# A change to a kernel

A Trainium2 kernel in raw Bass. Each change is traced through the code before it is run; then its result is given, and at the end why.

## The inputs

From the reference program:

~~~python
D_MODEL = 1024
BATCH = 1
SEQ = 1024
DEPTH = 2
QBLOCK = 128
WINDOW = 128
EPS = 1e-6
ROPE_THETA = 10000.0
MLA_HEADS = D_MODEL // 128
MLA_Q_RANK = D_MODEL // 4
MLA_KV_RANK = D_MODEL // 8
MLA_NOPE = 64
MLA_ROPE = 32
MLA_V = 64
SWA_HEADS = D_MODEL // 128
SWA_KV_HEADS = SWA_HEADS // 4
SWA_HEAD_DIM = 64
FOX_HEADS = D_MODEL // 64
FOX_HEAD_DIM = 64
FOX_WIDTH = FOX_HEADS * FOX_HEAD_DIM
FORGET_BIAS_INIT = 2.0
EVEN_WIDTH = MLA_HEADS * MLA_V + SWA_HEADS * SWA_HEAD_DIM
EVEN_SPLITS = (MLA_Q_RANK, MLA_KV_RANK, MLA_ROPE, SWA_HEADS * SWA_HEAD_DIM,
               SWA_KV_HEADS * SWA_HEAD_DIM, SWA_KV_HEADS * SWA_HEAD_DIM, EVEN_WIDTH)
ODD_SPLITS = (FOX_WIDTH, FOX_WIDTH, FOX_WIDTH, FOX_HEADS, FOX_WIDTH)
N_EVEN = (DEPTH + 1) // 2
N_ODD = DEPTH // 2
DEPTH_2 = 1
MIX_WIDTH = D_MODEL
MLSTM_WIDTH = D_MODEL // 2
MLSTM_HEADS = 4
MLSTM_HEAD_DIM = MLSTM_WIDTH // MLSTM_HEADS
CHUNK = 64
CONV_WIDTH = 4
POOL_WIDTH = MIX_WIDTH - MLSTM_WIDTH
MEM_LEN = 256
def setup_inputs(seed=0):
    out = dict(first_inputs(seed))
    for name, value in second_inputs(seed + 1).items():
        if name != "x":
            out[name + "_2"] = value
    return out
def setup_inputs(seed=0):
    import zlib
    import numpy as np
    out = dict(_drawn_inputs(seed))
    spreads = {}
    factors = {'e_g_in': 3.056,
     'e_g_q_a': 8.0,
     'e_g_kv_a': 8.0,
     'e_sinks': 36.514,
     'b_i_2': 64.0,
     'head_norm_g_2': 4.912,
     'router_bias_2': 2.912,
     'ln_moe_b_2': 2.853,
     'o_g_in': 8.0,
     'o_b_f': 5.364,
     'pool_scale_2': 3.677}
    for name, (base, spread) in spreads.items():
        noise = np.random.default_rng([zlib.crc32(name.encode()), seed]).standard_normal(out[name].shape)
        drawn = base * np.exp(spread * noise) if base else spread * noise
        out[name] = __import__('jax').numpy.asarray(drawn.astype(out[name].dtype))
    for name, factor in factors.items():
        out[name] = (out[name] * factor).astype(out[name].dtype)
    return out
~~~

## The kernel

This version passes the check below. Parts that the changes do not touch are left out, as marked.

~~~python
from contextlib import ExitStack
import concourse.bass as bass
from concourse import mybir
F32 = mybir.dt.float32
BF16 = mybir.dt.bfloat16
I32 = mybir.dt.int32
U32 = mybir.dt.uint32
ALU = mybir.AluOpType
ACT = mybir.ActivationFunctionType
AXX = mybir.AxisListType.X
MUL, ADD, SUB, MAX, MIN = ALU.mult, ALU.add, ALU.subtract, ALU.max, ALU.min
S = 1024
D = 1024
NT = 8
# ... lines 15 to 42 left out
KW = 256
class Event:
    def __init__(self, sem, base=0):
        self.sem, self.base, self.n = sem, base, 0
# ... lines 47 to 60 left out
    def wait_ge(self, event, value):
        if value > self.seen.get(id(event), 0):
            self.eng.wait_ge(event.sem, event.base + value)
            self.seen[id(event)] = value
class Chain:
    def __init__(self, eng, sem):
        self.eng, self.sem, self.n = eng, sem, 0
# ... lines 68 to 72 left out
def program(nc, x, positions, e_g_in, e_w_in, e_g_q_a, e_w_q_up, e_g_kv_a, e_w_kv_up, e_sinks, e_w_out,
# ... lines 74 to 78 left out
    with ctx:
        def event(name):
            return Event(ctx.enter_context(nc.semaphore(name)))
        vec, act, pe, pool, sync = nc.vector, nc.scalar, nc.tensor, nc.gpsimd, nc.sync
        A = ctx.enter_context(nc.sbuf_tensor("arena", [128, 52920], F32))
        PS = ctx.enter_context(nc.psum_tensor("banks", [128, 4096], F32))
# ... lines 85 to 102 left out
        OT = area(32 * KW).rearrange("p (k s) -> p k s", k=8)
        WR = [area(16 * KW) for _ in range(4)]
        X0 = top[0]
        XB = [area(4 * KW) for _ in range(3)]
# ... lines 107 to 113 left out
        def bank(b, n=1):
            return PS[:, 512 * b:512 * (b + n)]
        def cols(buf, t):
            return buf[:, :, 128 * t:128 * t + 128]
        def tiled(buf, k):
            return buf.rearrange("p (k c) -> p k c", k=k)
# ... lines 120 to 159 left out
        V = Waits(vec)
        C = Waits(act)
        P = Waits(pe)
        G = Waits(pool)
        Y = Waits(sync)
        vs = Chain(vec, c_v.sem)
# ... lines 166 to 198 left out
        CQT, CKVT, KPT = OT[:, 6:8, :], OT[:, 5, :], OT[0:32, 4, :]
# ... lines 200 to 275 left out
        def turn_tile(src, n, b4=4, b5=5):
            for half in range(2):
                view = bank(b4 if half == 0 else b5)
                for j in range(4):
                    k = 4 * half + j
                    m = tr(view[:, 128 * j:128 * j + 128], src[:, 128 * k:128 * k + 128])
                m.then_inc(n.sem, 1)
# ... lines 283 to 291 left out
        def pe_entry():
            P.wait_ge(d_c, 16)
            P.wait_ge(const_done, 3)
            for i in range(NT + 2):
                if i < NT:
# ... lines 297 to 299 left out
                    turn_tile(XN[i % 2], x_turned)
# ... lines 301 to 323 left out
        def act_entry():
# ... lines 325 to 327 left out
            for i in range(NT + 2):
# ... lines 329 to 336 left out
                if i < NT:
                    C.wait_ge(x_turned, 2 * i + 1)
                    act.activation(HT[:, 0:4, 128 * i:128 * i + 128], tiled(bank(4), 4), ACT.Copy).then_inc(ht_a.sem, 1)
# ... lines 340 to 347 left out
        def dve_entry():
# ... lines 349 to 353 left out
            for i in range(NT + 3):
# ... lines 355 to 366 left out
                if i >= 3:
# ... lines 368 to 370 left out
                    vec.tensor_copy(OT[:, 6:8, 128 * t:128 * t + 128], tiled(tb[:, 0:256], 2))
# ... lines 372 to 434 left out
        def act_queries():
            meet(C, entry_over)
            for i in range(NT + 1):
                if i < NT:
# ... lines 439 to 441 left out
                    for n in range(2):
                        act.activation(qt[:, 384 * n:384 * n + 384], sb[:, 512 * n:512 * n + 384], ACT.Copy, scale=MSC)
                    act.activation(VM[:, i, :], gb, ACT.Copy, scale=0.5).then_inc(v_out.sem, 1)
                if i >= 1:
                    t = i - 1
                    C.wait_ge(q_turned, 2 * t + 1)
                    act.activation(QT8[0:96, 0:4, 128 * t:128 * t + 128], tiled(bank(4)[0:96, :], 4),
                                   ACT.Copy).then_inc(qt_a.sem, 1)
# ... lines 450 to 553 left out
        def act_attention(st, PT, filler):
            for s in range(st.n + 4):
# ... lines 556 to 564 left out
                if 1 <= s <= st.n:
                    i = s - 1
                    t = i % 16 // 2
                    for c in range(1 + t // 4):
                        if st.turn["p", i, c] % 2:
# ... lines 570 to 572 left out
                            act.activation(PT[i % 2][:, 512 * c:512 * c + w], bank(5)[:, 0:w],
                                           ACT.Copy).then_inc(pt_a.sem, 1)
                i = s - 3
                if 0 <= i < st.n and i % 2 and st.turn["o", i] % 2:
                    t = i % 16 // 2
                    st.turned(C, ("o", i))
                    act.activation(OT[:, i // 16, 128 * t:128 * t + 128], bank(5)[:, 0:128],
                                   ACT.Copy).then_inc(pt_a.sem, 1)
        def dve_attention(st, PT, gate, gate_ready, filler):
            for s in range(st.n + 4):
# ... lines 583 to 587 left out
                if 1 <= s <= st.n:
# ... lines 589 to 591 left out
                    vs(vec.reciprocal(at8[i % 6][:, 2:3], at8[i % 6][:, 1:2]))
# ... lines 593 to 611 left out
                if 0 <= i < st.n and i % 2 and st.turn["o", i] % 2 == 0:
                    t = i % 16 // 2
                    st.turned(V, ("o", i))
                    vec.tensor_copy(OT[:, i // 16, 128 * t:128 * t + 128], bank(4)[:, 0:128]).then_inc(pt_v.sem, 1)
# ... lines 616 to 623 left out
        PT_M = [OT[:, 6, :], OT[:, 7, :]]
# ... lines 625 to 664 left out
        def act_mla_unit(q, u):
            C.wait_ge(f_pe, mla.f + 10 * q + u + 1)
            zb = mla_bank(q, u)
            if u < 2:
                C.wait_ge(s_done, mla.s + 16 * (q - 1))
                for h in range(2):
                    m = act.activation(KA[2 * (q % 2) + h][0:64, 512 * u:512 * u + 512], zb[64 * h:64 * h + 64, :], ACT.Copy)
# ... lines 672 to 742 left out
        def act_swa_filler(u, b):
            C.wait_ge(f_pe, swa_f + u + 1)
            q, j = (u - 10) // 10, u % 10
            if u < 2:
                for g in range(2):
                    for h in range(2):
                        m = act.activation(KS[g][64 * h:64 * h + 64, 512 * u:512 * u + 512],
                                           bank(b)[64 * g:64 * g + 64, :], ACT.Copy)
                m.then_inc(f_a.sem, 1)
            elif u < 10:
                act.activation(VS[:, u - 2, :], bank(b)[:, 0:128], ACT.Copy, scale=0.5).then_inc(f_a.sem, 1)
            elif j < 2:
                C.wait_ge(ws_done, 8 * (q - 1))
                act.activation(QS[q % 2][:, 512 * j:512 * j + 512], bank(b), ACT.Copy, scale=0.125).then_inc(f_a.sem, 1)
# ... lines 757 to 824 left out
        def act_swa():
# ... lines 826 to 828 left out
            for s in range(32 + 3):
# ... lines 830 to 839 left out
                if 1 <= s <= 32:
# ... lines 841 to 845 left out
                    act.activation(tiled(PW[i % 4], 2)[:, :, lo:256], tiled(bank(4 + k % 2), 2)[:, :, lo:256],
                                   ACT.Copy).then_inc(sw_out.sem, 1)
                if s >= 3:
# ... lines 849 to 851 left out
                    act.activation(OT[:, 4 + i // 8, 128 * (i % 8):128 * (i % 8) + 128], bank(4 + k % 2)[:, 0:128],
                                   ACT.Copy).then_inc(sw_out.sem, 1)
                for u in swa_units(s)[1:]:
                    act_swa_filler(u, 7)
        def dve_swa():
# ... lines 857 to 859 left out
            for s in range(32 + 2):
# ... lines 861 to 878 left out
                if 1 <= s <= 32:
# ... lines 880 to 883 left out
                    vs(vec.reciprocal(a8[:, 6:8], a8[:, 4:6]))
# ... lines 885 to 890 left out
                    V.wait_ge(sw_pv, i + 1)
                    V.wait_ge(gate_done, swa_g + 8 * p + t + 1)
                    if i >= 2:
                        V.wait_ge(sw_turned, swa_turn["o", i - 2] + 1)
                    vs.done()
                    for h in range(2):
                        m = vec.scalar_tensor_tensor(OG[i % 2][:, 64 * h:64 * h + 64], bank(6)[:, 64 * h:64 * h + 64],
                                                     a8[:, 6 + h:7 + h], GT[p % 2][:, t, 64 * h:64 * h + 64], MUL, MUL)
                    m.then_inc(sw_gated.sem, 1)
                for u in swa_units(s)[1:]:
                    dve_swa_filler(u, 7)
        def sp_window():
            wi = e_w_in[0]
            Y.wait_ge(f_pe, swa_f)
            Y.wait_ge(pv_done, 64)
            load_k(w_skv, wi[:, 928:1184], d_w[1])
            load_k(w_g2, wi[:, 1696:2208], d_w[2])
            load_k(w_o1[0], e_w_out[0][:, 0:512], d_w[3])
            Y.wait_ge(f_pe, swa_f + 50)
            load_k(w_o1[1], e_w_out[0][:, 512:1024], d_w[0])
        class Step:
            def __init__(self, sq):
                self.eps, self.pow, self.xn = eps_done.block(NT), pow_done.block(NT), xn_done.block(NT)
                self.sq = sq_done.block(NT) if sq else None
                self.turn, self.a, self.v = x_turned.block(2 * NT), ht_a.block(NT), ht_v.block(NT)
                self.proj, self.res = proj_done.block(NT), res_done.block(NT)
        def load_tile(src, t, st):
            d = d_x[t % 3]
            load(XB[t % 3], src[128 * t:128 * t + 128, :], d)
        def x_landed(eng, base, t):
            eng.wait_ge(d_x[t % 3], base[t % 3] + 16 * (t // 3 + 1))
        def x_block():
            return [d.block(16 * n) for d, n in zip(d_x, (3, 3, 2))]
        x_entry = x_block()
        def pe_out(st, w, names, before, more=None, ahead=None):
            meet(P, before)
            for n in names:
                landed(P, n)
            for i in range(NT + 2):
                if i < NT:
                    sb = bank(2 * (i % 2), 2)
                    P.wait_ge(res_done, st.res + i - 1)
                    for n in range(2):
                        for k in range(NK):
                            m = mm(sb[:, 512 * n:512 * n + 512], OT[:, k, 128 * i:128 * i + 128], w[n][:, k, :], k == 0, k == 7)
                    m.then_inc(proj_done.sem, 1)
                elif i == NT and ahead is not None:
                    ahead()
                if 1 <= i <= NT:
                    P.wait_ge(xn_done, st.xn + i)
                    P.wait_ge(ht_a, st.a + i - 1)
                    P.wait_ge(ht_v, st.v + i - 1)
                    turn_tile(XN[(i - 1) % 2], x_turned)
                if i >= 2 and more is not None:
                    P.wait_ge(ht_a, st.a + i - 1)
                    P.wait_ge(ht_v, st.v + i - 1)
                    more(i - 2)
        def act_turned(st, t):
            C.wait_ge(x_turned, st.turn + 2 * t + 1)
            act.activation(HT[:, 0:4, 128 * t:128 * t + 128], tiled(bank(4), 4), ACT.Copy).then_inc(ht_a.sem, 1)
        def dve_turned(st, t):
            V.wait_ge(x_turned, st.turn + 2 * t + 2)
            vec.tensor_copy(HT[:, 4:8, 128 * t:128 * t + 128], tiled(bank(5), 4)).then_inc(ht_v.sem, 1)
        def act_out_rms(st, before, stored):
            meet(C, before)
            for i in range(NT + 1):
                if i < NT:
                    C.wait_ge(res_done, st.res + i + 1)
                    C.wait_ge(x_turned, st.turn + 2 * i - 2)
                    if stored is not None and i >= 2:
                        C.wait_ge(d_sn[i % 2], stored[i % 2] + 16 * (i // 2))
                    act.activation(XN[i % 2], XB[i % 3], ACT.Square, scale=1.0 / 32.0,
                                   accum_out=ent[i % 3][:, 0:1]).then_inc(sq_done.sem, 1)
                if i >= 1:
                    act_turned(st, i - 1)
        def dve_out_rms(st, before, xb, gains):
            meet(V, before)
            for i in range(NT + 1):
                if i < NT:
                    s, buf = ent[i % 3], XB[i % 3]
# ... lines 971 to 983 stand in the diff
                G.wait_ge(eps_done, st.eps + i + 1)
                root(s[:, 2:3], s[:, 1:2]).then_inc(pow_done.sem, 1)
        GN_O = scr(48, 1024)
        out1 = Step(True)
        g_out1 = d_g.block(16)
        x_out1 = x_block()
        s_out1 = [d.block(16 * n) for d, n in zip(d_sx, (3, 3, 2))]
        out1_over = over(res_done, xn_done, ht_a, ht_v, x_turned, proj_done)
        def sp_out1():
            meet(Y, swa_over)
            load(GN_O, row(o_g_in[0]), d_g)
            for t in range(3):
                load_tile(x[0], t, out1)
            for t in range(NT):
                Y.wait_ge(res_done, out1.res + t + 1)
                sync.dma_start(x1[128 * t:128 * t + 128, :], XB[t % 3]).then_inc(d_sx[t % 3].sem, 16)
                if t + 3 < NT:
                    Y.wait_ge(xn_done, out1.xn + t + 1)
                    Y.wait_ge(d_sx[t % 3], s_out1[t % 3] + 16 * (t // 3 + 1))
                    load_tile(x[0], t + 3, out1)
        def stored_all(eng):
            for d, n in x1_stored:
                eng.wait_ge(d, n)
        x1_stored = over(*d_sx)
        QA = [scr(4 * i, 1024) for i in range(4)]
        KF = [scr(16 + 4 * i, 1024) for i in range(4)]
        VG = [tiled(scr(32 + 8 * i, 2048), 8) for i in range(2)]
        PT_F = [scr(56, 1024), WR[0][:, 0:1024]]
        LC, NLC = XB[0], XB[1]
        bfc = stats(1)
        d_wf, d_bf = event("forget_weights_landed"), event("forget_bias_landed")
        wf_zero = event("gate_weights_zeroed")
        d_aug = [event(f"decay_rows_landed_{i}") for i in range(4)]
        ff_proj, ff_biased, ff_exp, decay_done = event("forget_projected"), event("forget_biased"), event("forget_exp"), event("decay_summed")
        for d in d_aug:
            d.block(32 * 4)
        fox = Attention(8, 12)
        fox_over = over(og_done, pt_a, pt_v, f_a, gate_done, p_turned, pv_done)
        def load_fox(p):
            wo_ = o_w_in[0]
            for j, at in enumerate((0, 1024, 2048, 3088)):
                load_k(fw[p][:, :, 128 * j:128 * j + 128], wo_[:, at + 128 * p:at + 128 * p + 128], d_w[1 + p % 3])
        def sp_fox_first():
            load(WF[:, :, 0:16], o_w_in[0][:, 3072:3088].rearrange("(k p) c -> p k c", p=128), d_wf)
            load(bfc[0:16, :], o_b_f[0].rearrange("(p a) -> p a", a=1), d_bf)
            load_fox(0)
            load_fox(1)
        def sp_fox():
            Y.wait_ge(proj_done, out1.proj + NT)
            load_fox(2)
            Y.wait_ge(decay_done, 2)
            for p in range(8):
                par = p % 2
                if p >= 2:
                    Y.wait_ge(s_done, fox.s + 16 * (p - 1))
                for h in range(2):
                    b = 2 * par + h
                    load(QA[b][64:65, :], LC[2 * p + h:2 * p + h + 1, :], d_aug[b])
                    load(KF[b][65:66, :], NLC[2 * p + h:2 * p + h + 1, :], d_aug[b])
                if p >= 1 and p + 2 < 8:
                    Y.wait_ge(f_pe, fox.f + 12 * p)
                    load_fox(p + 2)
            Y.wait_ge(f_pe, fox.f + 84)
            load_k(w_o2[0], o_w_out[0][:, 0:512], d_w[3])
            load_k(w_o2[1], o_w_out[0][:, 512:1024], d_w[1])
        def fox_q(p, h, t):
            return QA[2 * (p % 2) + h][0:66, 128 * t:128 * t + 128]
        def fox_k(p, h, b, w):
            return KF[2 * (p % 2) + h][0:66, b:b + w]
        def fox_v(p, h, b):
            return VG[p % 2][:, b, 64 * h:64 * h + 64]
        def fox_gate(p, h, t):
            return VG[p % 2][:, t, 128 + 64 * h:192 + 64 * h]
        def fox_gate_ready(p, t):
            return fox.g + 8 * p + t + 1
        FOX_BANKS = (0, 1, 6, 7)
        def fox_bank(q, j):
            return bank(7) if q else bank(FOX_BANKS[j % 4])
        def pe_forget(n):
            for k in range(NK):
# ... lines 1064 to 1088 left out
        def act_fox_filler(q, j):
# ... lines 1090 to 1094 left out
            if j < 4:
                w, n = j // 2, j % 2
                C.wait_ge(s_done, fox.s + 16 * (q - 1))
                for h in range(2):
                    m = act.activation((QA, KF)[w][2 * (q % 2) + h][0:64, 512 * n:512 * n + 512],
                                       zb[64 * h:64 * h + 64, :], ACT.Copy, scale=(0.125, 1.0)[w])
                m.then_inc(f_a.sem, 1)
            else:
                t = j - 4
                C.wait_ge(pv_done, fox.pv + 16 * (q - 1))
                act.activation(VG[q % 2][:, t, 0:128], zb[:, 0:128], ACT.Copy, scale=0.5)
# ... lines 1106 to 1196 left out
            def bank(self, key):
                return bank(6 + self.of[key][0] % 2)
# ... lines 1199 to 1212 left out
        CV = [(OT[:, 4, :], OT[:, 5, :]), (scr(4.5, 1024), scr(8.5, 1024))]
        VO = [tiled(XW[:, 0:2080], 8), tiled(scr(16.5, 2080), 8)]
        KTM = [tiled(OT[:, 6, :], 8), tiled(scr(24.625, 1024), 8)]
        WBC = [OT[:, 7, :], scr(37, 1024)]
# ... lines 1217 to 1331 left out
        def act_mix_prepare(h, j):
            if j == 1 or j == 2 and h:
                act_mix_tanh(h, j - 1)
            if j < 2:
                zb = zb_of(h, j)
                C.wait_ge(conv_done, (j, 2 - 2 * j)[h] if h < 2 else 2 * h - 1 + j)
                for n in range(2):
                    mix.made(C, ("qk"[j], h, n))
                    act.activation(zb[:, 3 + 512 * n:515 + 512 * n], mix.bank(("qk"[j], h, n)), ACT.Copy).then_inc(f_a.sem, 1)
            elif j < 6:
                C.wait_ge(hn_done, 8 * (h - 1))
                C.wait_ge(z_done, 8 * (h - 1))
                for t in (2 * j - 4, 2 * j - 3):
                    mix.made(C, ("vo", h, t))
                    zb = mix.bank(("vo", h, t))
                    act.activation(VO[h % 2][:, t, 0:128], zb[:, 0:128], ACT.Copy)
# ... lines 1348 to 1515 left out
        def act_mixer():
# ... lines 1517 to 1524 left out
            for s in range(32 + 3):
# ... lines 1526 to 1529 left out
                if s >= 3:
# ... lines 1531 to 1533 left out
                    act.activation(OT[:, h, 128 * t:128 * t + 128], bank(4)[:, 0:128], ACT.Copy).then_inc(hn_out.sem, 1)
# ... lines 1535 to 1543 left out
        def dve_chunk(i):
# ... lines 1545 to 1562 left out
            vs(vec.reciprocal(s[:, 0:1], s[:, 0:1]))
# ... lines 1564 to 1609 left out
                else:
                    dve_pools(s)
        def pool_mixer():
            for i in range(32):
                s = NUM[i % 5][:, 136:152]
                G.wait_ge(ch_eps, i + 1)
                root(s[:, 11:12], s[:, 10:11]).then_inc(ch_root.sem, 1)
        UP = [EX, XW[:, 0:1024]]
        UM = [ZB[0][:, 0:1024], ZB[1][:, 0:1024]]
        def pe_pools(s):
            for piece in POOLS.get(s, ()):
                g = piece[1]
                if piece[0] == "u":
                    n = piece[2]
                    landed(P, "pools")
                    ub = mix.free(piece)
                    for k in range(NK):
                        m = mm(ub, w_pin[:, k, 128 * g:128 * g + 128], HT[:, k, 512 * n:512 * n + 512], k == 0, k == 7)
                    m.then_inc(f_pe.sem, 1)
                else:
                    landed(P, "pool mix")
                    P.wait_ge(pool_in, 4 - g)
                    for n in range(2):
                        mm(mix.free(("pm", g, n)), w_pmix[:, g, :], UM[g % 2][:, 512 * n:512 * n + 512], True,
                           True).then_inc(f_pe.sem, 1)
        def act_pools(s):
            for piece in POOLS.get(s, ()):
                if piece[0] == "u":
                    g, n = piece[1:]
                    C.wait_ge(pool_in, 2 - g)
                    C.wait_ge(silu_done, 8)
                    if g % 2 == 0:
                        C.wait_ge(hn_done, 24)
                    mix.made(C, piece)
                    act.activation(UP[1 - g % 2][:, 512 * n:512 * n + 512], mix.bank(piece), ACT.Copy).then_inc(f_a.sem, 1)
        def dve_pools(s):
            for piece in POOLS.get(s - 1, ()):
                g = piece[1]
                if piece[0] == "pm":
                    V.wait_ge(z_done, 24)
                    for n in range(2):
                        mix.made(V, ("pm", g, n))
                        vec.tensor_scalar(OT[:, 4 + g, 512 * n:512 * n + 512], mix.bank(("pm", g, n)), PSC[:, g:g + 1],
                                          None, MUL).then_inc(f_v.sem, 1)
            for piece in POOLS.get(s - 1, ()):
                g = piece[1]
                if piece[0] == "u" and piece[2] == 1:
                    u, cur, sh = UP[1 - g % 2], UP[1 - g % 2], 1
                    win = 2 ** (g + 1)
                    mix.emptied(V, ("u", g, 1))
                    for n in range(g + 1):
                        o = (T0, T1)[n % 2]
                        vs(vec.tensor_copy(o[:, 0:sh], cur[:, 0:sh]))
                        vs(vec.tensor_tensor(o[:, sh:1024], cur[:, sh:1024], cur[:, 0:1024 - sh], ADD))
                        vs.done()
                        cur = o
                        sh *= 2
                    vs(vec.tensor_tensor(cur[:, 0:16], cur[:, 0:16], CST[:, C_IC + 16 * g:C_IC + 16 * g + 16], MUL))
                    vs.done()
                    if g < 2:
                        mix.made(V, ("pm", g + 2, 1))
                    vec.tensor_tensor(UM[g % 2][:, 0:16], cur[:, 0:16], u[:, 0:16], SUB)
                    vec.scalar_tensor_tensor(UM[g % 2][:, 16:1024], cur[:, 16:1024], 1.0 / win, u[:, 16:1024], MUL,
                                             SUB).then_inc(pool_in.sem, 1)
        lnst = [stats(18) for _ in range(3)]
        GN_L, BN_L = scr(44, 1024), scr(48, 1024)
        def dve_layer_stats(s, buf, eps=LN_EPS):
            for h in range(2):
                vs(vec.bn_stats(s[:, 6 * h:6 * h + 6], buf[:, 512 * h:512 * h + 512]))
            vs.done()
            vs(vec.bn_aggr(s[:, 12:14], s[:, 0:12]))
            vs.done()
            vec.tensor_scalar(s[:, 14:15], s[:, 13:14], eps, None, ADD).then_inc(eps_done.sem, 1)
        def dve_out_ln(st, before, xb, gains, stored, per=16):
            meet(V, before)
            for i in range(NT + 2):
                if i < NT:
                    s, buf = lnst[i % 3], XB[i % 3]
                    V.wait_ge(proj_done, st.proj + i + 1)
                    x_landed(V, xb, i)
# ... lines 1690 to 1695 stand in the diff
                    if i >= 2:
                        V.wait_ge(d_sn[i % 2], stored[i % 2] + per * (i // 2))
                    xn = XN[i % 2]
                    vs(vec.tensor_scalar(xn, buf, s[:, 12:13], s[:, 15:16], SUB, MUL))
                    vs.done()
# ... lines 1701 to 1708 stand in the diff
                if t == NT - 1 and ahead is not None:
                    ahead()
                act_turned(st, t)
        def pool_ln(st):
            for i in range(NT):
                s = lnst[i % 3]
                G.wait_ge(eps_done, st.eps + i + 1)
                root(s[:, 15:16], s[:, 14:15]).then_inc(pow_done.sem, 1)
        def sp_out_ln(st, src, *dst):
            for t in range(NT):
                Y.wait_ge(xn_done, st.xn + t + 1)
                for d in dst:
                    sync.dma_start(d[128 * t:128 * t + 128, :], XN[t % 2]).then_inc(d_sn[t % 2].sem, 16)
                if t + 3 < NT:
                    load_tile(src, t + 3, st)
        out3 = Step(False)
        g_out3 = d_g.block(32)
        x_out3 = x_block()
        s_out3 = [d.block(16 * 4) for d in d_sn]
        x3_stored = over(*d_sn)
        out3_over = over(res_done, xn_done, ht_a, ht_v, x_turned, proj_done)
        def sp_out3():
            meet(Y, mix_over)
            for d, n in x2_stored:
                Y.wait_ge(d, n)
            load(GN_L, row(ln_mix_g_2[0]), d_g)
            load(BN_L, row(ln_mix_b_2[0]), d_g)
            for t in range(3):
                load_tile(x2, t, out3)
            load(MEM, mem_2[0].rearrange("(t p) c -> p t c", p=128), d_mem)
            load_k(wx[0], w_xkv_2[0][:, 0:512], d_w[0])
            load_k(wx[1], w_xkv_2[0][:, 512:1024], d_w[2])
            sp_out_ln(out3, x2, x3)
        MEM = tiled(scr(0, 2048), 2)
        MT = tiled(scr(8, 2048), 8)
        KX = tiled(scr(16, 2048), 8)
        VX = tiled(scr(24, 2048), 2)
        PX = [scr(32, 1024), scr(36, 1024)]
        PXT = [scr(40, 1024), scr(44, 1024)]
        OX = [scr(48, 1024), XB[0]]
        ent8 = [stats(12) for _ in range(3)]
        d_mem = d_aug[2].again()
        xs_done, xm_done, xe_done = event("cross_scores"), event("cross_max"), event("cross_exponentials")
        mem_turned, mem_a = event("memory_turned"), event("memory_out_by_act")
        mem_turned.block(4)
        mem_a.block(4)
        px_turned, px_a, px_v = mem_turned.again(), mem_a.again(), event("cross_out_by_dve")
        xv_done, xo_done = event("cross_values"), event("cross_scaled")
        ox_turned, ox_a, ox_v = event("cross_rows_turned"), event("cross_rows_out_by_act"), event("cross_rows_out_by_dve")
        order = [(("k", j, c), "a") for j in range(2) for c in range(4)]
        order += [(("v", j, t), "v") for j in range(2) for t in range(2)]
        order += [(("q", j, c, n), "a") for j in range(2) for c in range(4) for n in range(2)]
        xu = Units(order)
        for e in (xs_done, xm_done, xe_done, px_a, px_v, ox_a, ox_v):
            e.block(NT)
        for e in (px_turned, ox_turned, xv_done, xo_done):
            e.block(2 * NT)
        cross_over = over(ox_a, ox_v, ox_turned, px_a, px_v, xo_done, xv_done)
        def sp_cross():
            meet(Y, out3_over)
            load_k(wx[2], w_xkv_2[0][:, 1024:1536], d_w[3])
            load_k(wx[3], w_xkv_2[0][:, 1536:2048], d_w[1])
            xu.made(Y, ("k", 0, 3))
            load_k(wq[0], w_xq_2[0][:, 0:512], d_w[0])
            xu.made(Y, ("k", 1, 3))
            load_k(wq[1], w_xq_2[0][:, 512:1024], d_w[2])
            xu.made(Y, ("v", 0, 1))
            load_k(w_o4[0], w_xo_2[0][:, 0:512], d_w[3])
            xu.made(Y, ("v", 1, 1))
            load_k(w_o4[1], w_xo_2[0][:, 512:1024], d_w[1])
        def pe_cross_keys(j, c):
            landed(P, f"memory {j}")
            kb = xu.free(("k", j, c))
            for k in range(NK):
                m = mm(kb[:, 0:256], wx[j][:, k, 128 * c:128 * c + 128], MT[:, k, :], k == 0, k == 7)
            m.then_inc(f_pe.sem, 1)
        def pe_cross_ahead():
            P.wait_ge(d_mem, 16)
            P.wait_ge(ht_a, out3.a + 7)
            P.wait_ge(ht_v, out3.v + 7)
            for t in range(2):
                P.wait_ge(mem_a, 2 * t)
                turn_tile(MEM[:, t, :], mem_turned)
            P.wait_ge(mem_a, 4)
            for c in range(2):
                pe_cross_keys(0, c)
        def pe_cross():
            meet(P, out3_over)
            for j in range(2):
                for c in range(4):
                    if (j, c) > (0, 1):
                        pe_cross_keys(j, c)
            for j in range(2):
                landed(P, f"memory {2 + j}")
                for t in range(2):
                    vb = xu.free(("v", j, t))
                    for k in range(NK):
                        m = mm(vb, MT[:, k, 128 * t:128 * t + 128], wx[2 + j][:, k, :], k == 0, k == 7)
                    m.then_inc(f_pe.sem, 1)
            for j in range(2):
                landed(P, f"cross {j}")
                for c in range(4):
                    for n in range(2):
                        qb = xu.free(("q", j, c, n))
                        for k in range(NK):
                            m = mm(qb, wq[j][:, k, 128 * c:128 * c + 128], HT[:, k, 512 * n:512 * n + 512], k == 0, k == 7)
                        m.then_inc(f_pe.sem, 1)
            xu.emptied(P, ("q", 1, 3, 1))
            xu.emptied(P, ("v", 1, 1))
            for s in range(NT + 3):
                if s < NT:
                    P.wait_ge(xe_done, s - 1)
                    sc = bank(2 * (s % 2), 2)
                    for h in range(4):
                        for k in range(2):
# ... lines 1824 to 1842 stand in the diff
                if 2 <= s <= NT + 1:
                    t = s - 2
                    P.wait_ge(px_a, t + 1)
                    P.wait_ge(px_v, t + 1)
                    for h2 in range(2):
                        P.wait_ge(xo_done, 2 * t - 1 + h2)
                        for h in (2 * h2, 2 * h2 + 1):
                            for k in range(2):
                                m = mm(bank(6 + h2)[:, 256 * (h % 2):256 * (h % 2) + 256],
# ... lines 1852 to 1857 stand in the diff
                    C.wait_ge(mem_turned, 2 * t + half + 1)
                    act.activation(MT[:, 4 * half:4 * half + 4, 128 * t:128 * t + 128], tiled(bank(4 + half), 4),
                                   ACT.Copy).then_inc(mem_a.sem, 1)
        def act_cross():
            meet(C, out3_over)
            for j in range(2):
                for c in range(4):
                    xu.made(C, ("k", j, c))
                    act.activation(KX[:, 4 * j + c, :], xu.bank(("k", j, c))[:, 0:256], ACT.Copy).then_inc(f_a.sem, 1)
            for j in range(2):
                for c in range(4):
                    for n in range(2):
                        xu.made(C, ("q", j, c, n))
# ... lines 1871 to 1876 stand in the diff
                    sc, e = bank(2 * (s % 2), 2), ent8[s % 3]
                    for h in range(4):
                        m = act.activation(PX[s % 2][:, 256 * h:256 * h + 256], sc[:, 256 * h:256 * h + 256], ACT.Exp,
                                           bias=e[:, h:h + 1], accum_out=e[:, 4 + h:5 + h])
                    m.then_inc(xe_done.sem, 1)
                if s >= 3:
# ... lines 1883 to 1893 stand in the diff
                V.wait_ge(d, n)
            for j in range(2):
                for t in range(2):
                    xu.made(V, ("v", j, t))
                    vec.tensor_copy(VX[:, t, 512 * j:512 * j + 512], xu.bank(("v", j, t))).then_inc(f_v.sem, 1)
            for s in range(NT + 3):
                if s < NT:
# ... lines 1901 to 1918 stand in the diff
                    V.wait_ge(ox_turned, 2 * t - 2)
                    vs.done()
                    for h2 in range(2):
                        V.wait_ge(xv_done, 2 * t + h2 + 1)
                        for h in (2 * h2, 2 * h2 + 1):
# ... lines 1924 to 1929 stand in the diff
        s_out4 = [d.block(32 * 4) for d in d_sn]
        x4_stored = over(*d_sn)
        r_done = event("routed")
        out4_over = over(res_done, xn_done, ht_a, ht_v, x_turned, proj_done, r_done)
        RW = tiled(scr(0, 128), 8)
        RBs = scr(0.5, 16)
        IO = scr(0.5625, 128)
        d_r = d_aug[3].again()
        WD = [scr(24, 2048), scr(32, 2048)]
        d_d = [d.again() for d in d_aug[0:2]]
        def load_expert(e):
            buf = wgu[e]
            load_k(buf[:, :, 0:256], w_gate_2[0][e], d_w[turns[e % 4]])
            load_k(buf[:, :, 256:512], w_up_2[0][e], d_w[turns[e % 4]])
        def load_down(e):
            load_k(tiled(WD[e % 2], 2), w_down_2[0][e], d_d[e % 2])
        def sp_out4():
            xu.made(Y, ("q", 1, 3, 1))
            load_expert(0)
            load_expert(1)
            meet(Y, cross_over)
            for d, n in x3_stored:
                Y.wait_ge(d, n)
            load(GN_L, row(ln_x_g_2[0]), d_g)
            load(BN_L, row(ln_x_b_2[0]), d_g)
            for t in range(3):
                load_tile(x3, t, out4)
            load(RW, router_w_2.rearrange("(k p) c -> p k c", p=128), d_r)
            load(RBs, row(router_bias_2), d_r)
            load(IO, cst[:, C_N:C_N + 128], d_r)
            load_down(0)
            load_down(1)
            sp_out_ln(out4, x3, x4, x5)
            Y.wait_ge(proj_done, out4.proj + NT)
            load_expert(2)
            load_expert(3)
        def pe_route(t):
            P.wait_ge(d_r, 48)
            for k in range(NK):
                m = mm(bank(6)[:, 16 * t:16 * t + 16], HT[:, k, 128 * t:128 * t + 128], RW[:, k, :], k == 0, k == 7)
            m.then_inc(r_done.sem, 1)
        r_at = [288]
        def rt(n):
            r_at[0] += n
            assert r_at[0] <= 24 * KW
            return SCR[:, r_at[0] - n:r_at[0]]
        SCO, SEL_, GWt, CH = rt(128), rt(128), rt(128), rt(128)
        M1, N1, M2, N2, TT = [rt(32) for _ in range(5)]
        GM = rt(8)
        EQ, NE, IGr, FR = rt(32), rt(32), rt(32), rt(16)
        BT, RK = rt(384), rt(128)
        ONE = rt(128)
        PRE, POS = rt(144), rt(128)
        SLOT, TMP, FAR = rt(128), rt(128), rt(128)
        D12, COL, LO, G12, MXC = rt(16), rt(16), rt(16), rt(16), rt(1)
        TOK, GSL = rt(8), rt(32)
        ROW, BLK = rt(2048), rt(512)
        r_exp, r_chosen, r_counted, r_row, r_idx, r_index = (
            event("router_exp"), event("chosen"), event("counted"), event("slot_row"), event("slots_counted"), event("slots_known"))
        flag_done, r_grow, r_gs, gs_done = event("flag_known"), event("slot_gate_row"), event("slot_gates_summed"), event("slot_gates_known")
        def v3(a, c):
            return a.rearrange("p (t c) -> p t c", c=c)
        def act_route():
            C.wait_ge(r_done, NT)
            act.activation(SCO, bank(6)[:, 0:128], ACT.Exp, scale=-1.0).then_inc(r_exp.sem, 1)
        def pe_route_slots():
            P.wait_ge(r_chosen, 1)
            mm(bank(7)[:, 0:128], CST[:, C_TR:C_TR + 128], CH, True, True)
            mm(bank(7)[:, 128:256], ONE, CH, True, True).then_inc(r_counted.sem, 1)
            for j in range(16):
                P.wait_ge(r_row, j + 1)
                m = mm(bank(6)[:, 0:32], ROW[:, 128 * j:128 * j + 128], BLK[:, 32 * j:32 * j + 32], j == 0, j == 15)
            m.then_inc(r_idx.sem, 1)
        def pe_slot_gates():
            P.wait_ge(r_index, 2)
            for j in range(16):
                P.wait_ge(r_grow, j + 1)
                m = mm(bank(6)[:, 0:32], ROW[:, 128 * j:128 * j + 128], BLK[:, 32 * j:32 * j + 32], j == 0, j == 15)
            m.then_inc(r_gs.sem, 1)
        def dve_route():
# ... lines 2010 to 2013 left out
            vs(vec.reciprocal(SCO, SCO))
# ... lines 2015 to 2106 left out
            vs(vec.reciprocal(GM, GM))
# ... lines 2108 to 2131 left out
        OTf = [OT[:, k, :] for k in range(8)]
# ... lines 2133 to 2230 left out
        def act_moe_turned(e):
            for b in range(2):
# ... lines 2233 to 2235 left out
                act.activation(XT[e % 2][:, 0:4, part(e, b)], tiled(bank(4)[:, 0:4 * w], 4), ACT.Copy).then_inc(xt_a.sem, 1)
# ... lines 2237 to 2293 left out
        def sp_all():
# ... lines 2295 to 2298 left out
            load(OT, x4.rearrange("(t p) c -> p t c", p=128), fb_x4)
# ... lines 2300 to 2306 left out
            for t in range(NT):
                sync.dma_start(x5[128 * t:128 * t + 128, :], OT[:, t, :]).then_inc(fb_st.sem, 16)
# ... lines 2309 to 2334 left out
        def act_all():
            for i in range(128):
# ... lines 2337 to 2341 left out
                act.activation(HF[i % 2], bank(4 + i % 2)[:, 0:256], ACT.Copy).then_inc(fb_tc.sem, 1)
        def dve_all():
            V.wait_ge(d_put, 512)
            V.wait_ge(fb_x4, 16)
            for i in range(128):
# ... lines 2347 to 2351 left out
                vf(vec.reciprocal(hs[:, 256:512], hs[:, 256:512]))
# ... lines 2353 to 2358 left out
                vec.tensor_tensor(OT[:, t, :], OT[:, t, :], bank(2 * (i % 2), 2), ADD).then_inc(fb_add.sem, 1)
# ... lines 2360 to 2531 left out
~~~

## The check

Each version is built for the chip and then run in the instruction-level simulator with its race detector on. The run must end, and the outputs must be finite and agree with the reference within bounds. A version can fail by a data race, a semaphore race, a deadlock, NaN or inf, wrong values, a read of memory that it has not written, or a refusal by the build. The simulator fills memory that was never written with NaN and refuses most reads of bytes that still belong to an earlier tile.

## Change 1, to the kernel above

~~~diff
--- before.py
+++ after.py
@@ -971,13 +971,14 @@
                     V.wait_ge(proj_done, st.proj + i + 1)
                     x_landed(V, xb, i)
                     vec.tensor_tensor(buf, buf, bank(2 * (i % 2), 2), ADD).then_inc(res_done.sem, 1)
+                if i >= 1:
+                    dve_turned(st, i - 1)
+                if i < NT:
                     V.wait_ge(sq_done, st.sq + i + 1)
                     vec.tensor_scalar(s[:, 1:2], s[:, 0:1], EPS, None, ADD).then_inc(eps_done.sem, 1)
                     V.wait_ge(d_g, gains)
                     V.wait_ge(pow_done, st.pow + i + 1)
                     vec.scalar_tensor_tensor(XN[i % 2], buf, s[:, 2:3], GN_O, MUL, MUL).then_inc(xn_done.sem, 1)
-                if i >= 1:
-                    dve_turned(st, i - 1)
         def pool_rms(st):
             for i in range(NT):
                 s = ent[i % 3]
@@ -1690,6 +1691,9 @@
                     vec.scalar_tensor_tensor(buf, buf, ALPHA, bank(2 * (i % 2), 2), MUL, ADD).then_inc(res_done.sem, 1)
                     V.wait_ge(res_done, st.res + i + 1)
                     dve_layer_stats(s, buf)
+                if 1 <= i <= NT:
+                    dve_turned(st, i - 1)
+                if i < NT:
                     V.wait_ge(d_g, gains)
                     V.wait_ge(pow_done, st.pow + i + 1)
                     V.wait_ge(x_turned, st.turn + 2 * i - 2)
@@ -1701,8 +1705,6 @@
                     vs(vec.tensor_tensor(xn, xn, GN_L, MUL))
                     vs.done()
                     vec.tensor_tensor(xn, xn, BN_L, ADD).then_inc(xn_done.sem, 1)
-                if 1 <= i <= NT:
-                    dve_turned(st, i - 1)
         def act_out_ln(st, before, ahead=None):
             meet(C, before)
             for t in range(NT):
@@ -1824,19 +1826,11 @@
                             m = mm(sc[:, 256 * h:256 * h + 256], OT[:, 2 * h + k, 128 * s:128 * s + 128], KX[:, 2 * h + k, :],
                                    k == 0, k == 1)
                     m.then_inc(xs_done.sem, 1)
-                if s >= 3:
-                    t = s - 3
-                    P.wait_ge(xo_done, 2 * t + 2)
-                    P.wait_ge(px_a, min(t + 2, NT))
-                    P.wait_ge(px_v, min(t + 2, NT))
-                    P.wait_ge(ox_a, t)
-                    P.wait_ge(ox_v, t)
-                    turn_tile(OX[t % 2], ox_turned)
                 if 1 <= s <= NT:
                     t = s - 1
                     P.wait_ge(xe_done, t + 1)
-                    P.wait_ge(ox_a, t - 2 + (t >= 2))
-                    P.wait_ge(ox_v, t - 2 + (t >= 2))
+                    P.wait_ge(ox_a, t - 2)
+                    P.wait_ge(ox_v, t - 2)
                     P.wait_ge(px_a, t)
                     P.wait_ge(px_v, t)
                     turn_tile(PX[t % 2], px_turned)
@@ -1852,6 +1846,14 @@
                                        PXT[t % 2][:, 256 * h + 128 * k:256 * h + 128 * k + 128],
                                        VX[:, k, 256 * h:256 * h + 256], k == 0, k == 1)
                         m.then_inc(xv_done.sem, 1)
+                if s >= 3:
+                    t = s - 3
+                    P.wait_ge(xo_done, 2 * t + 2)
+                    P.wait_ge(px_a, min(t + 3, NT))
+                    P.wait_ge(px_v, min(t + 3, NT))
+                    P.wait_ge(ox_a, t)
+                    P.wait_ge(ox_v, t)
+                    turn_tile(OX[t % 2], ox_turned)
         def act_cross_ahead():
             for t in range(2):
                 for half in range(2):
@@ -1871,6 +1873,11 @@
                         act.activation(OT[:, 4 * j + c, 512 * n:512 * n + 512], xu.bank(("q", j, c, n)), ACT.Copy,
                                        scale=1.0 / 16.0).then_inc(f_a.sem, 1)
             for s in range(NT + 3):
+                if 1 <= s <= NT:
+                    t = s - 1
+                    C.wait_ge(px_turned, 2 * t + 1)
+                    C.wait_ge(xv_done, 2 * t - 2)
+                    act.activation(PXT[t % 2][:, 0:512], bank(4), ACT.Copy).then_inc(px_a.sem, 1)
                 if s < NT:
                     C.wait_ge(xm_done, s + 1)
                     C.wait_ge(px_turned, 2 * s - 2)
@@ -1883,11 +1890,6 @@
                     t = s - 3
                     C.wait_ge(ox_turned, 2 * t + 1)
                     act.activation(OT[:, 0:4, 128 * t:128 * t + 128], tiled(bank(4), 4), ACT.Copy).then_inc(ox_a.sem, 1)
-                if 1 <= s <= NT:
-                    t = s - 1
-                    C.wait_ge(px_turned, 2 * t + 1)
-                    C.wait_ge(xv_done, 2 * t - 2)
-                    act.activation(PXT[t % 2][:, 0:512], bank(4), ACT.Copy).then_inc(px_a.sem, 1)
         def dve_cross():
             meet(V, out3_over)
             for d, n in x3_stored:
@@ -1901,18 +1903,14 @@
                     V.wait_ge(xs_done, s + 1)
                     vec.tensor_reduce(ent8[s % 3][:, 0:4], tiled(bank(2 * (s % 2), 2), 4), AXX, MAX,
                                       negate=True).then_inc(xm_done.sem, 1)
-                if s >= 3:
-                    t = s - 3
-                    V.wait_ge(ox_turned, 2 * t + 2)
-                    vec.tensor_copy(OT[:, 4:8, 128 * t:128 * t + 128], tiled(bank(5), 4)).then_inc(ox_v.sem, 1)
                 if 1 <= s <= NT:
                     t = s - 1
                     e = ent8[t % 3]
-                    V.wait_ge(xe_done, t + 1)
-                    vs(vec.reciprocal(e[:, 8:12], e[:, 4:8]))
                     V.wait_ge(px_turned, 2 * t + 2)
                     V.wait_ge(xv_done, 2 * t - 2)
                     vec.tensor_copy(PXT[t % 2][:, 512:1024], bank(5)).then_inc(px_v.sem, 1)
+                    V.wait_ge(xe_done, t + 1)
+                    vs(vec.reciprocal(e[:, 8:12], e[:, 4:8]))
                 if 2 <= s <= NT + 1:
                     t = s - 2
                     e = ent8[t % 3]
@@ -1924,6 +1922,10 @@
                             m = vec.tensor_scalar(OX[t % 2][:, 256 * h:256 * h + 256],
                                                   bank(6 + h2)[:, 256 * (h % 2):256 * (h % 2) + 256], e[:, 8 + h:9 + h], None, MUL)
                         m.then_inc(xo_done.sem, 1)
+                if s >= 3:
+                    t = s - 3
+                    V.wait_ge(ox_turned, 2 * t + 2)
+                    vec.tensor_copy(OT[:, 4:8, 128 * t:128 * t + 128], tiled(bank(5), 4)).then_inc(ox_v.sem, 1)
         out4 = Step(False)
         g_out4 = d_g.block(32)
         x_out4 = x_block()
~~~

### Trace

1. The hunks, in order.
 - `dve_out_rms`: `dve_turned(st, i - 1)` moves up, between the residual add and `V.wait_ge(sq_done, ...)`. It touches bank 5, HT[:, 4:8], x_turned and ht_v.
 - `dve_out_ln`, two hunks: the same move, to between `dve_layer_stats` and the d_g/pow_done waits.
 - `pe_cross`, two hunks: the OX turn goes to the end of the trip; its px_a/px_v waits go from t+2 to t+3; the PX turn's ox waits become t-2. Banks 4 and 5.
 - `act_cross`, two hunks: the PXT copy goes first in the trip.
 - `dve_cross`, two hunks: the ox_v copy goes last; the PXT copy precedes the xe_done wait and reciprocal.

2. RMS step: can the earlier `dve_turned` deadlock? DVE trip i waits for x_turned 2i, which is the turn of tile i-1. PE issues that in trip i after proj i, and needs xn_done i, ht_a i-1 and ht_v i-1.
 - xn i comes from DVE trip i-1.
 - ht_v i-1 comes from `dve_turned(i-2)`, also DVE trip i-1.
 - ht_a i-1 comes from ACT trip i-1, after Square(i-1), which needs only res_done i.
 Trip 0 has no turn. Trip 1 waits 2, trip 4 waits 8, and trip 8 waits 16, with no add in front. Every supplier lies earlier, so the order is acyclic.

3. RMS data: `s` and `buf` are set in the first `if i < NT` and used in the second under the same condition. XN[i%2] is written by Square after x_turned 2i-2, then by DVE after sq_done. The DVE read of buf still follows sq_done, and Square itself waited for res_done i+1, so the add has completed.

4. LN step: the same cycle argument holds without Square. `V.wait_ge(x_turned, st.turn + 2 * i - 2)` is already covered by the 2i wait. Stats reach SBUF through `vs.done()`, and the root through pow_done.

5. Does anything lean on ht_v implying a later xn? `pe_cross_ahead` waits `out3.v + 7`, then turns MEM into banks 4 and 5. That count still follows the DVE's copy of bank 5 for tile 6, and DVE's residual add of tile 7 precedes that copy. Turn 7 itself waits xn 8. Its DVE supplier needs x_turned 14 only, already issued in PE trip 7. Closed by `P.wait_ge(mem_a, 4)` and the ht waits.

6. Cross, PE banks 4 and 5. Sequence per trip s: PX(s-1), then PV(s-2), then OX(s-3).
 - Before PX(t) the last occupant is OX(t-3), from the end of trip t. Its copies bring ox to t-2, exactly the new wait. s=4: PX(3) waits ox 1, for OX(0). s=8: PX(7) waits ox 5, for OX(4), turned at s=7.
 - Before OX(t) the occupant is PX(t+2), whose copies give px t+3: s=3 waits 3. At s=9 `min` yields 8, and OX(5) is covered by ox_a 6. At s=10 OX(7) waits ox 7.
 Neither turn overwrites an unread bank.

7. Cross deadlock, middle trip s=5.
 - PE scores(5) need xe 4, from ACT trip 3. PX(4) needs xe 5 (ACT trip 4), ox 2 and px 4. PV(3) needs px 4 and xo up to 6, from DVE trip 4.
 - ACT copies PX(4) with px_turned 9 and xv 6 (PV(2), PE trip 4), then waits xm 6 for Exp.
 - DVE does max(5), copies bank 5 at px_turned 10, waits xe 5, then writes OX(3) after xv 7 and 8.
 - PE's OX(2) needs px 5, both copies ahead of any wait on that turn, and xo 6 from DVE trip 4.
 - The ox copies follow ox_turned 5 and 6.
 First trips: s=0 has scores, max and Exp only; s=1 adds PX(0) with nonpositive waits. Last trips need no scores. No cycle appears.

8. Buffer reuse.
 - PXT[t%2] is refilled after xv 2t-2, the end of PV(t-2).
 - PX[s%2] is rewritten after px_turned 2s-2.
 - OX is rewritten after ox_turned 2t-2; OX(t-2) is turned in PE trip t+1, before DVE trip t+2 needs it.
 - OT tile t is overwritten after ox_turned, later on PE than scores(t).

9. ent8, three deep: could reciprocal(s-3) still be reading columns 4:8 when Exp(s) accumulates? It runs in DVE trip s-2, and `vs.done()` in trip s-1 waits for it before max(s) raises xm. Columns 8:12 are read a trip after they are written, again behind `vs.done()`. The Chain body is left out; its calls are unchanged.

10. Each sem keeps one incrementing engine, and the operands are moved unaltered, so legality is unaffected. The riskiest access is the PX turn over banks just holding OX, closed by `P.wait_ge(ox_a, t - 2)` and its ox_v twin. Forecast: the version passes.

Verdict before the run: it passes the check (chance of passing: 93 in 100).

### Result

The version passed the check. It also gave the right result on a Trainium2 chip.

## Why change 1 passed

A near version failed with a data race:

~~~text
PsumBankConflict: PSUM bank conflict (core 0): PE WRITE(banks) and the earlier DVE READ(banks) both use PSUM bank 5, partitions 0-31, and nothing orders them: the earlier instruction is DVE instruction #2175 and engine PE is only synchronized with DVE instructions through #2174.
Prior Instruction I-17267 : DVE TensorCopy wait:S[memory_turned]>=6 out=[dt.float32@arena_set+46592:[[52920, 128], [1, 512]]] in=[dt.float32@banks_set+2560:[[4096, 128], [1, 512]]]  update:S[cross_out_by_dve]++1
[cut]
~~~

From that version to this one:

~~~diff
--- before.py
+++ after.py
@@ -1832,4 +1832,6 @@
                     P.wait_ge(ox_a, t - 2)
                     P.wait_ge(ox_v, t - 2)
+                    P.wait_ge(px_a, t)
+                    P.wait_ge(px_v, t)
                     turn_tile(PX[t % 2], px_turned)
                 if 2 <= s <= NT + 1:
~~~

The bank order of PE in the cross part is the weak point. From t = 3 on, the turn of PX(t) follows OX(t-3), which itself waited for px t, and `P.wait_ge(ox_a, t - 2)` with its ox_v twin covers the copies of OX(t-3).

For t = 1 and t = 2 no OX turn has yet come, so the last tenant of banks 4 and 5 is PX(t-1), and the ox waits are zero or negative. There `P.wait_ge(px_a, t)` and `P.wait_ge(px_v, t)` order the overwrite after the copies.

The near version lacks exactly these two lines. Its message names the DVE copy that waits for memory_turned 6, which is base 4 plus 2: the copy of PX(0) out of bank 5. PE's write is likely the turn of PX(1). That turn waits for xe 2, hence for max(1), which DVE issues just before the copy; max(1) is likely #2174. On bank 4, ACT's copy stands ahead of Exp(1) on its strict FIFO queue.

The deciding rule is the Trainium skill's, and the message applies it: accesses of two engines to one PSUM bank and quadrant must be ordered. The kernel before the change carried the same px waits.

The trace in hindsight. The forecast was right. Step 6 decided it, with a gap.

Step 6 is false in "Before PX(t) the last occupant is OX(t-3)": for t = 1 and 2 it is PX(t-1), held by the px waits, which the step does not count there. Step 10 therefore names only the ox pair.

Step 7 is false in "PX(0) with nonpositive waits": it also waits for xe_done 1.

Step 2 is false in "which needs only res_done i": Square(i-1) also waits for x_turned 2i-4, and for d_sn where `stored` is given. The cycle argument still holds. Step 5 is false in "needs x_turned 14 only": DVE trip 7 also waits for proj_done 8, pow_done 8, the loads of the tile and the gains, and d_sn; none of these waits on turn 7, so its conclusion stands.

Step 9 leans on the left-out Chain body; the pass settles that doubt for the simulator.

To carry over. When turns that share PSUM banks are reordered in a software pipeline, work out each bank's previous tenant separately for the first trips, where a later stage has not begun, and find the wait that covers that tenant's copy on each reading engine.
